# A change to a kernel

A Trainium2 kernel in Tile. Each change is traced through the code before it is run; then its result is given, and at the end why.

## The inputs

From the reference program:

~~~python
D_MODEL = 2048
BATCH = 1
SEQ = 1024
DEPTH = 1
GRID_W = 64
PLE_DIM = 256
D_ATTN = 1024
N_HEADS = 8
N_KV_HEADS = 2
HEAD_DIM = D_ATTN // N_HEADS
ROPE_THETA = 10000.0
Q_BLOCK = 128
D_SSM = 1024
SSM_GROUP = 16
N_SSM_GROUPS = D_SSM // SSM_GROUP
SSM_STATE = 64
DT_MIN = 0.001
DT_MAX = 0.1
D_MIX = D_ATTN + D_SSM
D_KV = N_KV_HEADS * HEAD_DIM
IN_SPLITS = (D_ATTN, D_KV, D_KV, D_ATTN, D_SSM, D_SSM)
D_IN = sum(IN_SPLITS)
EPS = 1e-6
kernel_name = "hybrid_gqa_axialrope_bis5_block"
~~~

The reference program's inputs, by name, type and shape:

~~~text
x: float32 [1, 1024, 2048]
p: float32 [1, 1, 1024, 256]
norm_mix: float32 [1, 2048]
w_in: float32 [1, 2048, 4608]
q_norm: float32 [1, 128]
k_norm: float32 [1, 128]
ssm_a_re: float32 [1, 2, 64, 64]
ssm_a_im: float32 [1, 2, 64, 64]
ssm_log_dt: float32 [1, 2, 64]
ssm_b_re: float32 [1, 2, 64, 64, 16]
ssm_b_im: float32 [1, 2, 64, 64, 16]
ssm_c_re: float32 [1, 2, 64, 16, 64]
ssm_c_im: float32 [1, 2, 64, 16, 64]
ssm_d: float32 [1, 1024]
w_glu: float32 [1, 1024, 2048]
b_glu: float32 [1, 2048]
w_out: float32 [1, 2048, 2048]
norm_ple: float32 [1, 2048]
w_ple_gate: float32 [1, 2048, 2048]
w_ple_proj: float32 [1, 256, 2048]
norm_final: float32 [2048]
~~~

## The kernel

This version passes the check below. Parts that the changes do not touch are left out, as marked.

~~~python
import math
from contextlib import ExitStack
import concourse.bass as bass
import concourse.tile as tile
from concourse import mybir
from concourse.masks import make_identity
from concourse._compat import with_exitstack
F32 = mybir.dt.float32
F32R = mybir.dt.float32r
I32 = mybir.dt.int32
ALU = mybir.AluOpType
AF = mybir.ActivationFunctionType
AX = mybir.AxisListType
SEQ = 1024
DM = 2048
KD = 16
HD = 128
NH = 8
NKV = 2
REP = NH // NKV
NG = 64
T = 8
C = 128
EPS = 1e-6
MAGIC = 12582912.0
# ... lines 26 to 30 left out
NPA, NPB = 60, 48
P_G, P_AR, P_AI, P_RHO, P_C = 0, 24, 40, 56, 57
P_E, P_W = 0, 24
class Lazy:
    def __init__(self, make):
        self.make, self.t = make, None
    def get(self):
        if self.t is None:
            self.t = self.make()
        return self.t
    def __getitem__(self, idx):
        return Lazy(lambda: self.get()[idx])
def ssm_params(nc, pool, are, aim, ldt, sgn, prm_a, prm_b):
    ops = []
    def g(a):
        return a.get() if isinstance(a, Lazy) else a
    def new(dt=F32):
        return Lazy(lambda: pool.tile([128, NG], dt, name="sp", tag="sp", bufs=28))
    def pair():
        return Lazy(lambda: pool.tile([128, 2, NG], F32, name="sq", tag="sq", bufs=10))
    def tt(a, b, op, out=None, eng=nc.vector):
        out = new() if out is None else out
        ops.append(lambda: eng.tensor_tensor(g(out), g(a), g(b), op))
        return out
    def mul(a, b, out=None):
        return tt(a, b, ALU.mult, out)
    def ts(a, s1, op0, s2=None, op1=None, out=None):
        out = new() if out is None else out
        if s2 is None:
            ops.append(lambda: nc.vector.tensor_scalar(g(out), g(a), s1, None, op0))
        else:
            ops.append(lambda: nc.vector.tensor_scalar(g(out), g(a), s1, s2, op0, op1))
        return out
    def stt(a, s, b, op0, op1, out=None):
        out = new() if out is None else out
        ops.append(lambda: nc.vector.scalar_tensor_tensor(g(out), g(a), s, g(b), op0, op1))
        return out
    def rnd(a):
        return ts(ts(a, MAGIC, ALU.add), -MAGIC, ALU.add)
    def horner(x, coefs):
        acc = ts(x, coefs[-1], ALU.mult)
        for c in coefs[-2::-1]:
            acc = stt(acc, c, x, ALU.add, ALU.mult)
        return acc
    def pow2(n):
        t = ts(n, 127.0, ALU.add, 8388608.0, ALU.mult)
        i = new(I32)
        ops.append(lambda: nc.vector.tensor_copy(g(i), g(t)))
        return Lazy(lambda: g(i).bitcast(F32))
    def exp_parts(x):
        n = rnd(ts(x, 1.0 / math.log(2.0), ALU.mult))
        r = stt(n, -LN2_HI, x, ALU.mult, ALU.add)
        r = stt(n, -LN2_LO, r, ALU.mult, ALU.add)
        p = horner(r, [1.0 / math.factorial(k) for k in range(1, 9)])
        n1 = ts(n, -126.0, ALU.max, 127.0, ALU.min)
        n2 = ts(tt(n, n1, ALU.subtract), -126.0, ALU.max, 127.0, ALU.min)
        return p, pow2(n1), pow2(n2)
    def both(a):
        return Lazy(lambda: g(a)[:, None, :].to_broadcast((128, 2, NG)))
    def cmul(a, b, eng=nc.vector):
        t1 = tt(a, both(b[:, 0]), ALU.mult, pair(), eng)
        t2 = tt(a, both(b[:, 1]), ALU.mult, pair(), eng)
        out = pair()
        tt(t1[:, 0], t2[:, 1], ALU.subtract, out[:, 0], eng)
        tt(t1[:, 1], t2[:, 0], ALU.add, out[:, 1], eng)
        return out
    def cols(part, j, step):
        return Lazy(lambda: prm_b.get()[part, :, j : j + step + 1 : step].rearrange("p g r -> p r g"))
    def copy(out, a, eng=nc.vector):
        ops.append(lambda: eng.tensor_copy(g(out), g(a)))
    def power(re, im, k, rot):
        pl = nc.gpsimd
        n = 1 << k
        if k == 0:
            ops.append(lambda: pl.memset(prm_a[:, :, re], 1.0))
            ops.append(lambda: pl.memset(prm_a[:, :, im], 0.0))
            for c, r in ((re, 0), (im, 1)):
                copy(prm_a[:, :, c + 1], rot[:, r], pl)
            return
        sh = (128, NG, n)
        src = [prm_a[:, :, c : c + n] for c in (re, im)]
        dst = [prm_a[:, :, c + n : c + 2 * n] for c in (re, im)]
        t = [prm_a[:, :, P_G + n * i : P_G + n * i + n] for i in range(2)]
        by = [Lazy(lambda i=i: g(rot[:, i])[:, :, None].to_broadcast(sh)) for i in range(2)]
        for o, x, op in ((0, 0, ALU.subtract), (1, 1, ALU.add)):
            tt(src[0], by[x], ALU.mult, t[0], pl)
            tt(src[1], by[1 - x], ALU.mult, t[1], pl)
            tt(t[0], t[1], op, dst[o], pl)
    x = ts(ldt, -250.0, ALU.max, 150.0, ALU.min)
    p, f1, f2 = exp_parts(x)
    dt = mul(stt(p, 1.0, f1, ALU.add, ALU.mult), f2)
    lre = ts(are, -1e-4, ALU.min)
    xa = ts(mul(lre, dt), -250.0, ALU.max)
    p, f1, f2 = exp_parts(xa)
    f = mul(f1, f2)
    em1 = tt(mul(f, p), ts(f, -1.0, ALU.add), ALU.add)
    rho = ts(em1, 1.0, ALU.add)
    th = mul(aim, dt)
    k = rnd(ts(th, 1.0 / math.pi, ALU.mult))
    r = stt(k, -PI1, th, ALU.mult, ALU.add)
    r = stt(k, -PI2, r, ALU.mult, ALU.add)
    r = stt(k, -PI3, r, ALU.mult, ALU.add)
    half = ts(k, 0.5, ALU.mult)
    d = tt(half, rnd(half), ALU.subtract)
    sg1 = stt(d, -8.0, d, ALU.mult, ALU.mult)
    sg = ts(sg1, 1.0, ALU.add)
    w = mul(r, r)
    u = pair()
    q = horner(w, [(-1.0) ** j / math.factorial(2 * j + 1) for j in range(1, 7)])
    sn = mul(stt(q, 1.0, r, ALU.add, ALU.mult), sg, u[:, 1])
    cm = horner(w, [(-1.0) ** j / math.factorial(2 * j) for j in range(1, 8)])
    cm1 = tt(mul(cm, sg), sg1, ALU.add)
    cs = ts(cm1, 1.0, ALU.add, out=u[:, 0])
    ph = u
    for _ in range(3):
        ph = cmul(ph, ph)
    rot = pair()
    copy(rot[:, 0], ph[:, 0])
    ts(ph[:, 1], sgn, ALU.mult, out=rot[:, 1])
    conj = pair()
    copy(conj[:, 0], ph[:, 0])
    ts(ph[:, 1], -1.0, ALU.mult, out=conj[:, 1])
    pl = nc.gpsimd
    for j in range(7):
        if j < 4:
            power(P_AR, P_AI, j, rot)
        else:
            power(P_G + 8, P_G + 16, j - 4, rot)
        if j < 6:
            rot = cmul(rot, rot, pl)
    ops.append(lambda: pl.tensor_scalar(prm_a[:, :, P_G : P_G + 8], prm_a[:, :, P_G + 16 : P_G + 24], -1.0, None, ALU.mult))
    lam = pair()
    l1 = tt(mul(em1, cs), cm1, ALU.add)
    li = mul(rho, sn, lam[:, 1])
    mul(rho, cs, lam[:, 0])
    den = tt(mul(lre, lre), mul(aim, aim), ALU.add)
    rden = new()
    ops.append(lambda: nc.vector.reciprocal(g(rden), g(den)))
    mul(tt(mul(l1, lre), mul(li, aim), ALU.add), rden, prm_a[:, :, P_C + 1])
    mul(tt(mul(li, lre), mul(l1, aim), ALU.subtract), rden, prm_a[:, :, P_C + 2])
    ts(prm_a[:, :, P_C + 2], -1.0, ALU.mult, out=prm_a[:, :, P_C])
    rho2 = mul(rho, rho)
    rho4 = mul(rho2, rho2)
    mul(rho4, rho4, prm_a[:, :, P_RHO])
    ops.append("table a")
    e0 = pair()
    ops.append(lambda: nc.vector.memset(g(e0[:, 0]), 1.0))
    ops.append(lambda: nc.vector.memset(g(e0[:, 1]), 0.0))
    e = e0
    fw, bw = slice(0, 64), slice(64, 128)
    for n in range(T + 1):
        if n < T:
            for part, t in ((fw, T - 1 - n), (bw, n)):
                copy(cols(part, P_W + t, 8), e[part])
        if n > 0:
            c = cmul(e, conj)
            for part, t in ((fw, T - n), (bw, n - 1)):
                copy(cols(part, P_E + 8 + t, 8), c[part])
        if n < T:
            e = cmul(e, lam) if n else lam
    for a, b in ((P_E + 16, P_E), (P_W, P_W + 16), (P_W + 8, P_W + 8)):
        ops.append(lambda a=a, b=b: nc.vector.tensor_scalar(
            prm_b.get()[:, :, b : b + 8], prm_b.get()[:, :, a : a + 8], -1.0, None, ALU.mult))
    ops.append("table b")
    return ops
class Kernel:
    NBIG = 33
    BUFS = {
        "W": 2, "tab": 1, "E": 1, "WT": 1, "r1": 1, "r2": 1, "vr": 1, "z": 1,
        "tz": 2, "tq": 2, "zz": 1, "t4": 1,
    }
    XRAW = ("tz", "tq", "zz", "t4")
    CYCLE = ("W", "W", "tab", "E", "WT", "r1", "r2", "vr", "z")
    W_DMA, W_SPLIT = 4, 2
    SSM_PERIOD = 13
    def __init__(self, ctx, tc, ins, out):
        self.tc, self.nc, self.ctx = tc, tc.nc, ctx
        self.i, self.out = ins, out
        def pool(name, **kw):
            return ctx.enter_context(tc.tile_pool(name=name, **kw))
        self.const = pool("const", bufs=1)
        self.big = pool("big", bufs=self.NBIG)
        self.wp = pool("wp", bufs=4)
        self.sm = pool("sm", bufs=1)
        self.ps = pool("ps", bufs=1, space=bass.MemoryType.PSUM)
        self.dr = pool("dr", bufs=1, space=bass.MemoryType.DRAM)
        self.ncyc = 0
        self.bgs, self.fq, self.nt, self.paced = [], [], 0, False
    def bg(self, gen):
        self.bgs.append(gen)
    def tick(self):
        self.nt += 1
        for g in list(self.bgs):
            try:
                next(g)
            except StopIteration:
                self.bgs.remove(g)
        if self.fq and self.fq[0][0] <= self.nt and (not self.paced or self.nt % 5 != 4):
            self.fill(*self.fq.pop(0)[1:])
    def drain(self):
        while self.bgs or self.fq:
            self.tick()
    def b4(self, name, shape=(128, SEQ), dt=F32):
        return self.big.tile(list(shape), dt, name=name, tag="big")
    def t2k(self, tag, shape=(128, 512), dt=F32):
        pool = self.sm if tag in self.XRAW else self.sp
        return pool.tile(list(shape), dt, name=tag, tag=tag, bufs=self.BUFS[tag])
    def cyc(self, tags=CYCLE):
        self.ncyc += 1
        return self.t2k(tags[(self.ncyc - 1) % len(tags)])
    def psA(self, name):
        return self.ps.tile([128, SEQ], F32, name=name, tag="A", bufs=2)
    def psC(self, name, shape=(128, 512)):
        return self.ps.tile(list(shape), F32, name=name, tag="C", bufs=4)
    @staticmethod
    def half(h):
        return slice(512 * h, 512 * h + 512)
    def split(self, H, L, src, scale=None):
        nc = self.nc
        if scale is None:
            nc.scalar.copy(H, src)
            nc.vector.tensor_tensor(L, src, H.bitcast(F32), ALU.subtract)
        else:
            nc.scalar.activation(H, src, AF.Copy, scale=scale)
            nc.vector.scalar_tensor_tensor(L, src, scale, H.bitcast(F32), ALU.mult, ALU.subtract)
    def split_pool(self, H, L, src):
        nc = self.nc
        nc.gpsimd.tensor_copy(H, src)
        nc.gpsimd.tensor_tensor(L, src, H.bitcast(F32), ALU.subtract)
    def rsqrt(self, ss, n, out, ev=None):
        nc = self.nc
        m = ss.shape[-1]
        w = self.t2k("tq", (128, 3, NH * T))
        v, r, t = w[:, 0, :m], w[:, 1, :m], w[:, 2, :m]
        if ev is None:
            nc.vector.tensor_scalar(v, ss, 1.0 / n, EPS, ALU.mult, ALU.add)
        else:
            for j in range(0, m, T):
                nc.vector.scalar_tensor_tensor(v[:, j : j + T], ss[:, j : j + T], 1.0 / n, ev, ALU.mult, ALU.add)
        nc.scalar.activation(r, v, AF.Sqrt)
        nc.vector.reciprocal(r, r)
        nc.vector.tensor_tensor(t, r, r, ALU.mult)
        nc.vector.tensor_tensor(t, t, v, ALU.mult)
        nc.vector.tensor_scalar(t, t, -0.5, 1.5, ALU.mult, ALU.add)
        nc.vector.tensor_tensor(out, r, t, ALU.mult)
    def colsum(self, sqs):
        pc = self.psC("cs")
        for i, sq in enumerate(sqs):
            for b in range(4):
                c, s = 4 * i + b, slice(128 * b, 128 * b + 128)
                self.nc.tensor.matmul(pc[:, c : c + 1], sq[:, s], self.ones[:, 0:1], start=True, stop=True)
        return pc[:, 0 : 4 * len(sqs)]
    def spread(self, cols):
        dg = self.t2k("tq", (128, 4, 128))
        for b in range(4):
            self.nc.vector.tensor_scalar(dg[:, b], self.ident, cols[:, b : b + 1], None, ALU.mult)
        return dg.rearrange("p b c -> p (b c)")
    def rows(self, dg):
        pc = self.psC("bc")
        self.nc.tensor.matmul(pc, self.ones, dg, start=True, stop=True)
        return pc
    def w_plan(self):
        q = []
        def tile_(w, nk):
            q.extend((w[:, 128 * j : 128 * min(j + 4, nk)], min(4, nk - j)) for j in range(0, nk, 4))
        w_in = self.i["w_in"]
        first = self.order[:2]
        for j in range(4):
            for kind, n in first:
                q.append((w_in[self.COL[kind] + n, :, self.half(j)], 4))
        for kind, n in self.order[2:]:
            tile_(w_in[self.COL[kind] + n], KD)
        self.w_end = len(q)
        for _ in range(2):
            for n in range(16):
                tile_(self.i["w_gate"][n], 16)
                tile_(self.i["w_proj"][n], 2)
        self.wq = q
        self.w_raw, self.w_hl = [], []
        self.wi = 0
    def w_dma(self):
        src, k = self.wq[len(self.w_raw)]
        raw = self.wp.tile([128, 512], F32, name="wraw", tag="wraw", bufs=3)
        self.nc.sync.dma_start(raw[:, : k * 128], src)
        self.w_raw.append(raw)
    def w_split(self):
        n = len(self.w_hl)
        k = self.wq[n][1]
        H = self.wp.tile([128, 4, 128], F32R, name="wH", tag="wH", bufs=4)
        L = self.wp.tile([128, 4, 128], F32R, name="wL", tag="wL", bufs=4)
        self.split(H[:, :k], L[:, :k], self.w_raw[n].rearrange("p (k m) -> p k m", m=128)[:, :k])
        self.w_raw[n] = None
        self.w_hl.append((H, L))
    def w_next(self):
        n = self.wi
        while len(self.w_raw) < min(n + self.W_DMA + 1, self.w_end):
            while len(self.w_hl) < len(self.w_raw) - 2:
                self.w_split()
            self.w_dma()
        while len(self.w_hl) < min(n + self.W_SPLIT + 1, self.w_end):
            self.w_split()
        self.wi += 1
        r = self.w_hl[n]
        self.w_hl[n] = None
        return r
    def sw_plan(self):
        self.su = []
        for w, pairs, k0 in (
            (self.i["w_glu"], [(n, n + 8) for n in range(8)], 0),
            (self.i["w_out"], [(2 * m, 2 * m + 1) for m in range(8)], 0),
            (self.i["w_out"], [(2 * m, 2 * m + 1) for m in range(8)], 8),
        ):
            for pr in pairs:
                self.su.append([w[n][:, 128 * k : 128 * k + 512] for n in pr for k in (k0, k0 + 4)])
        self.sr, self.shl, self.sg = {}, {}, 0
    def sw_dma(self, u, blocks):
        if u < len(self.su):
            for j in blocks:
                r = self.bk.tile([128, 512], F32, name="sraw", tag="sraw", bufs=6)
                self.nc.sync.dma_start(r, self.su[u][j])
                self.sr[u, j] = r
    def sw_sum(self, u, o, a, b, op):
        if o not in self.sr and isinstance(o[1], str):
            self.sr[o] = self.wp.tile([128, 512], F32, name="wraw", tag="wraw", bufs=3)
        eng = self.nc.vector if 18 <= u < 23 else self.nc.gpsimd
        eng.tensor_tensor(self.sr[o], self.sr[a], self.sr[b], op)
    def sw_prep(self, g):
        u, i = divmod(g, 7)
        if u >= len(self.su):
            return
        A11, A12, A21, A22, S1, S2 = ((u, j) for j in (0, 1, 2, 3, "s1", "s2"))
        src = (A11, A12, S2, A11, S1, A12, A22)[i]
        H = self.wp.tile([128, 4, 128], F32R, name="wH", tag="wH", bufs=4)
        L = self.wp.tile([128, 4, 128], F32R, name="wL", tag="wL", bufs=4)
        raw = self.sr[src].rearrange("p (k m) -> p k m", m=128)
        hp = self.ps.tile([128, 4, 128], F32, name="hp", tag="A", bufs=2)
# ... lines 367 to 370 left out
        if i == 0:
            self.sw_sum(u, S1, A21, A22, ALU.add)
            self.sw_sum(u, S2, S1, A11, ALU.subtract)
        elif i == 1:
            self.sw_sum(u, A11, A11, A21, ALU.subtract)
            del self.sr[A21]
        elif i == 2:
            self.sw_sum(u, A12, A12, S2, ALU.subtract)
            del self.sr[S2]
        elif i == 3:
            del self.sr[A11]
            self.sw_dma(u + 1, (0, 1))
        elif i == 4:
            del self.sr[S1]
        elif i == 5:
            del self.sr[A12]
            self.sw_dma(u + 1, (2, 3))
        else:
            del self.sr[A22]
    def sw_next(self):
        g = self.sg
        self.sg += 1
        for j in range(g, g + 4):
            if j not in self.shl:
                self.sw_prep(j)
        return self.shl.pop(g)
    def consts(self):
        nc, c = self.nc, self.const
        self.vec = c.tile([128, 80], F32, name="vec")
        nc.sync.dma_start(self.vec, self.i["vec"])
        self.g_mix = self.vec[:, 0:16]
        self.g_ple = self.vec[:, 16:32]
        self.g_fin = self.vec[:, 32:48]
        self.b_glu = self.vec[:, 48:64]
        self.g_q = self.vec[:, 64:65]
        self.g_k = self.vec[:, 65:66]
        self.ident = c.tile([128, 128], F32, name="ident")
        make_identity(nc, self.ident)
        self.ones = c.tile([128, 128], F32, name="ones")
        nc.gpsimd.memset(self.ones, 1.0)
        self.dT = c.tile([64, NG], F32, name="dT")
        self.rope_t = c.tile([128, 2, 64], F32, name="rope_t")
        self.Bm = []
        for j in range(2):
            t = c.tile([128, 2, 2, 48], F32, name=f"Bm{j}")
            nc.gpsimd.memset(t, 0.0)
            self.Bm.append(t)
        self.rq = c.tile([128, NH * T], F32, name="rq")
        self.rqs = c.tile([128, NH * T], F32, name="rqs")
        self.rk = c.tile([128, T], F32, name="rk")
        self.ev = c.tile([128, T], F32, name="ev")
        self.xsq = c.tile([128, SEQ], F32, name="xsq")
    def scratch(self):
        def d(name, shape=(128, SEQ)):
            return self.dr.tile(list(shape), F32, name=name)
        self.d_u = [d(f"d_u{n}", (T, 128, C)) for n in range(8)]
        self.d_y = [d(f"d_y{n}", (T, 128, C)) for n in range(8)]
        self.d_ga = [d(f"d_ga{n}") for n in range(8)]
        self.d_gs = [d(f"d_gs{n}") for n in range(8)]
        self.d_q = [d(f"d_q{n}") for n in range(NH)]
        self.d_k = [d(f"d_k{n}") for n in range(NKV)]
        self.d_v = [d(f"d_v{n}") for n in range(NKV)]
        self.d_o = [d(f"d_o{n}") for n in range(NH)]
        self.d_y2 = [d(f"d_y2_{n}") for n in range(8)]
        self.d_ms = [d(f"d_ms{n}") for n in range(8)]
        self.d_p = [d(f"d_p{n}") for n in range(KD)]
        self.d_h = [d(f"d_h{n}") for n in range(KD)]
        self.d_t = [[d(f"d_t{s}_{k}", (2, 128, SEQ)) for k in range(4)] for s in range(3)]
        self.d_pa = d("d_pa", (128, NG, NPA))
        self.d_pb = d("d_pb", (128, NG, NPB))
    def x_dma(self, k):
        if k >= KD:
            return
        xt = self.xp.tile([128, SEQ], F32, name="xraw", tag="xraw", bufs=5)
        for s in [self.half(0), self.half(1)] if k == 0 else [slice(0, SEQ)]:
            self.nc.sync.dma_start(xt[:, s], self.i["xT"][k][:, s])
        self.xraw.append(xt)
    def x_split(self, k):
        H = self.b4(f"hH{k}", dt=F32R)
        L = self.b4(f"hL{k}", dt=F32R)
        self.hH.append(H)
        self.hL.append(L)
        for s in [self.half(0), self.half(1)] if k == 0 else [slice(0, SEQ)]:
            self.split(H[:, s], L[:, s], self.xraw[k][:, s], self.g_mix[:, k : k + 1])
    def x_sq(self, k):
        nc = self.nc
        xt = self.xraw[k]
        self.xraw[k] = None
        if k == 0:
            nc.scalar.activation(self.xsq, xt, AF.Square)
            return
        sq = self.xp.tile([128, SEQ], F32, name="xq", tag="xq", bufs=2)
        nc.scalar.activation(sq, xt, AF.Square)
        nc.vector.tensor_tensor(self.xsq, self.xsq, sq, ALU.add)
    def x_rstd(self):
        self.rstd = self.xsq
        pc = self.colsum([self.xsq[:, self.half(h)] for h in range(2)])
        yield
        self.rsqrt(pc, DM, self.rk)
        self.nc.vector.tensor_scalar(self.ev, pc, EPS / DM, EPS * EPS, ALU.mult, ALU.add)
        dg = [self.spread(self.rk[:, 4 * h : 4 * h + 4]) for h in range(2)]
        for _ in range(4):
            yield
        for h in range(2):
            r = self.rows(dg[h])
            self.nc.vector.tensor_copy(self.xsq[:, self.half(h)], r)
        yield
    def mm_k(self, ps, w, kk, k):
        nc = self.nc
        H, L = w
        rH, rL = self.hH[k], self.hL[k]
        for h in range(2):
            s = self.half(h)
            nc.tensor.matmul(ps[h], H[:, kk, :], rH[:, s], start=(k == 0), stop=False)
            nc.tensor.matmul(ps[h], H[:, kk, :], rL[:, s], start=False, stop=False)
        for h in range(2):
            nc.tensor.matmul(ps[h], L[:, kk, :], rH[:, self.half(h)], start=False, stop=(k == KD - 1))
    def psA2(self, name):
        t = self.psA(name)
        return [t[:, 0:512], t[:, 512:1024]]
    def inproj(self, kind, n, ps=None):
        ps = self.psA2(f"z{kind}{n}") if ps is None else ps
        for k in range(KD):
            if k % 4 == 0:
                w = self.w_next()
            self.mm_k(ps, w, k % 4, k)
            self.tick()
        self.bg(getattr(self, "fin_" + kind)(n, ps))
    def evac(self, ps, h):
        z = self.t2k("tz")
        self.nc.vector.tensor_tensor(z, ps[h], self.rstd[:, self.half(h)], ALU.mult)
        return z, self.half(h)
    def fin_u(self, j, ps):
        for h in range(2):
            z, s = self.evac(ps, h)
            yield
            self.nc.sync.dma_start(
                self.d_u[j][4 * h : 4 * h + 4].rearrange("t f c -> f t c"), z.rearrange("p (t c) -> p t c", t=4)
            )
    def fin_gate(self, dst, ps):
        for h in range(2):
            z, s = self.evac(ps, h)
            self.nc.scalar.activation(z, z, AF.Silu)
            yield
            yield
            self.nc.sync.dma_start(dst[:, s], z)
    def fin_ga(self, j, ps):
        return self.fin_gate(self.d_ga[j], ps)
    def fin_gs(self, j, ps):
        return self.fin_gate(self.d_gs[j], ps)
    def fin_v(self, j, ps):
        nc = self.nc
        zs = [self.evac(ps, h) for h in range(2)]
        for _ in range(8):
            yield
        os_ = []
        for z, s in zs:
            pc = self.psC("vtr")
            for b in range(4):
                nc.tensor.transpose(pc[:, 128 * b : 128 * b + 128], z[:, 128 * b : 128 * b + 128], self.ident)
            o = self.t2k("tq")
            nc.scalar.copy(o, pc)
            os_.append((o, s))
            yield
        for o, s in os_:
            yield
            nc.sync.dma_start(self.d_v[j][:, s], o)
    def rope_ap(self, which, p, h):
        n = p.stop - p.start
        if p.start < 64:
            return self.rope_t[p, which, 0:16][:, None, :, None].to_broadcast((n, 4, 16, 8))
        a = self.rope_t[p, which, 32 * h : 32 * h + 32].rearrange("p (t j) -> p t j", t=4)
        return a[:, :, None, :].to_broadcast((n, 4, 16, 8))
    def rope(self, z, dst):
        nc = self.nc
        def v4(a):
            return a.rearrange("p (t b j) -> p t b j", t=4, j=8)
        t2 = self.t2k("t4", (128, SEQ))
        for a in range(4):
            b = a ^ 1
            nc.sync.dma_start(t2[32 * b : 32 * b + 32], z[32 * a : 32 * a + 32])
        for _ in range(4):
            yield
        for h in range(2):
            s = self.half(h)
            for p in (slice(0, 64), slice(64, 128)):
                nc.vector.tensor_tensor(v4(t2[p, s]), v4(t2[p, s]), self.rope_ap(1, p, h), ALU.mult)
                nc.vector.tensor_tensor(v4(z[p, s]), v4(z[p, s]), self.rope_ap(0, p, h), ALU.mult)
                yield
            nc.vector.tensor_tensor(z[:, s], z[:, s], t2[:, s], ALU.add)
        yield
        yield
        nc.sync.dma_start(dst, z)
    def evac_qk(self, ps, g):
        nc = self.nc
        z = self.t2k("zz", (128, SEQ))
        sq = [self.t2k("tq") for _ in range(2)]
        for h in range(2):
            nc.scalar.activation(z[:, self.half(h)], ps[h], AF.Copy, scale=g)
        for h in range(2):
            nc.scalar.activation(sq[h], ps[h], AF.Square)
        return z, sq
    def fin_q(self, j, ps):
        nc = self.nc
        z, sq = self.evac_qk(ps, self.g_q)
        yield
        yield
        thread = self.rope(z, self.d_q[j])
        for _ in range(7):
            next(thread)
            yield
        pc = self.colsum(sq)
        next(thread)
        yield
        nc.vector.tensor_copy(self.rq[:, T * j : T * j + T], pc)
        yield from thread
        if j == NH - 1:
            self.rsqrt(self.rq, HD, self.rqs, self.ev)
            nc.vector.tensor_scalar(self.rqs, self.rqs, HD ** -0.5, None, ALU.mult)
            nc.vector.tensor_scalar(self.rq, self.rqs, -1.0, None, ALU.mult)
    def fin_k(self, j, ps):
        nc = self.nc
        z, sq = self.evac_qk(ps, self.g_k)
        for _ in range(7):
            yield
        pc = self.colsum(sq)
        yield
        self.rsqrt(pc, HD, self.rk, self.ev)
        dg = [self.spread(self.rk[:, 4 * h : 4 * h + 4]) for h in range(2)]
        for _ in range(9):
            yield
        for h in range(2):
            s = self.half(h)
            nc.vector.tensor_tensor(z[:, s], self.rows(dg[h]), z[:, s], ALU.mult)
            yield
        yield
        yield from self.rope(z, self.d_k[j])
    def params(self, pool):
        nc = self.nc
        src = {}
        for k in ("a_re", "a_im", "ldt"):
            src[k] = pool.tile([128, NG], F32, name=k)
            nc.sync.dma_start(src[k], self.i[k])
        nc.sync.dma_start(self.dT[32:48], self.i["dT"])
        nc.sync.dma_start(self.rope_t, self.i["rope"])
        sgn = pool.tile([128, 1], F32, name="sgn")
        nc.gpsimd.memset(sgn[0:64], 1.0)
        nc.gpsimd.memset(sgn[64:128], -1.0)
        def table(cols):
            return pool.tile([128, NG, cols], F32, name="prm", tag="prm", bufs=1)
# ... lines 621 to 635 left out
    def ssm_load(self, b):
        sm, nc = self.sp, self.nc
        gs = slice(2 * b, 2 * b + 2)
        pa = sm.tile([128, 2, NPA], F32, name="pa", tag="pa", bufs=2)
        nc.sync.dma_start(pa, self.d_pa[:, gs])
        pb = sm.tile([128, 2, NPB], F32, name="pb", tag="pb", bufs=2)
        nc.sync.dma_start(pb, self.d_pb[:, gs])
        bc = sm.tile([128, 2, 4, 16], F32, name="bc", tag="bc", bufs=2)
        nc.sync.dma_start(bc, self.i["bc"][:, gs])
        return pa, pb, bc
    def ssm_outer(self, dst, xr, xi, p1, p2):
        gp = self.nc.gpsimd
        tmp = self.sp.tile([128, 2, 16, 16], F32, name="ot", tag="ot", bufs=1)
        d = dst.rearrange("p g r (t h) -> p g (r t) h", h=16)
        sh = (128, 2, 16, 16)
        for out, x, pw in ((d, xr, p1), (tmp, xi, p2)):
            gp.tensor_tensor(out, x[:, :, None, :].to_broadcast(sh), pw[:, :, :, None].to_broadcast(sh), ALU.mult)
        gp.tensor_tensor(d, d, tmp, ALU.add)
    def ssm_E(self, b, pa, pb, bc):
        nc, gp, sm = self.nc, self.nc.gpsimd, self.sp
        bb = sm.tile([128, 2, 2, 16], F32, name="bb", tag="bb", bufs=1)
        bt = sm.tile([128, 2, 2, 16], F32, name="bt", tag="ot", bufs=1)
# ... lines 658 to 670 left out
        E = self.t2k("E", (128, 2, 2, 128))
        self.ssm_outer(E, bb[:, :, 0], bb[:, :, 1], pb[:, :, P_E + 8 : P_E + 24], pb[:, :, P_E : P_E + 16])
        return E
    def ssm_W(self, b, pa, pb, bc):
        sm, nc = self.sp, self.nc
        W = self.t2k("W", (128, 2, 2, 128))
# ... lines 677 to 685 left out
        d0 = sm.tile([128, 2, C], F32, name="d0", tag="d0", bufs=1)
# ... lines 687 to 689 left out
    def ssm_WT(self, E):
        nc = self.nc
        tr = self.psC("etr", (128, 2, 2, 128))
        for ri in range(2):
            for g in range(2):
                nc.tensor.transpose(tr[:, ri, g, :], E[:, g, ri, :], self.ident)
        WT = self.t2k("WT", (128, 2, 2, 128))
        nc.scalar.copy(WT, tr)
        return WT
    def ssm_U(self, b):
        U = self.sp.tile([128, 2, C], F32, name="U", tag="U", bufs=2)
        j, g0 = b // 4, (b % 4) * 32
        for g in range(2):
            self.nc.sync.dma_start(U[:, g, :], self.d_u[j][:, g0 + 16 * g : g0 + 16 * g + 16, :])
        return U
    def ssm(self):
# ... lines 706 to 710 left out
        E = self.ssm_E(0, *ld[0])
        Wn = self.ssm_W(0, *ld[0])
        U = self.ssm_U(0)
        for _ in range(9):
            yield
        WT = self.ssm_WT(E)
# ... lines 717 to 719 left out
        def f(a):
            return a.rearrange("p g c -> p (g c)")
        def f4(a):
            return a.rearrange("p r (g c) -> p r g c", c=C)
        for b in range(nb):
# ... lines 725 to 727 left out
            V = self.psC("V", sh)
# ... lines 729 to 744 left out
            N = 2 * C
# ... lines 746 to 760 left out
            k0 = sm.tile([16, 2, 16], F32, name="k0", tag="k0", bufs=1)
# ... lines 762 to 766 left out
            ks = sm.tile([48, 2, T, 16], F32, name="ks", tag="ks", bufs=1)
# ... lines 768 to 770 left out
            if b + 1 < nb:
                E = self.ssm_E(b + 1, *ld[(b + 1) % 2])
# ... lines 773 to 777 left out
            S = self.t2k("vr", sh)
# ... lines 779 to 784 left out
            kd = self.dr.tile([16, 2, 240], F32, name="kd", tag="kd", bufs=3)
# ... lines 786 to 790 left out
            M = sm.tile([128, 2, 128], F32, name="M", tag="M", bufs=1)
# ... lines 792 to 801 left out
            if b + 1 < nb:
                WT = self.ssm_WT(E)
# ... lines 804 to 808 left out
            Y = self.psC("Y", (128, 2, C))
# ... lines 810 to 815 left out
            ys = sm.tile([128, 2, C], F32, name="ys", tag="ys", bufs=1)
# ... lines 817 to 822 left out
            if b + 1 < nb:
                U = Un
    def load_split(self, name, src, raw, pool=False):
        H, L = self.b4(name + "H", dt=F32R), self.b4(name + "L", dt=F32R)
# ... lines 827 to 837 left out
    def load_ga(self, h):
        ga = self.b4(f"ga{h}")
        self.nc.sync.dma_start(ga, self.d_ga[h])
        self.att[f"ga{h}"] = ga
    def attn_scores(self, b):
# ... lines 843 to 846 left out
        S = self.psA(f"S{h}_{t}")
# ... lines 848 to 856 left out
        mx = sm.tile([128, 4], F32, name="mx", tag="mx", bufs=6)
        return S, mx, col
    def attn_max(self, S, mx, col):
        nc = self.nc
        nc.vector.reduce_max(mx[:, 0:1], S, axis=AX.X)
        nc.vector.tensor_tensor(mx[:, 1:2], mx[:, 0:1], self.rq[:, col : col + 1], ALU.mult)
    def attn_exp(self, S, mx, col):
        P = self.b4(f"P{col}")
        self.nc.scalar.activation(
            P, S, AF.Exp, bias=mx[:, 1:2], scale=self.rqs[:, col : col + 1], accum_out=mx[:, 2:3]
        )
        return P, mx
    def attn_norm(self, P, mx):
        nc = self.nc
        nc.scalar.activation(P[:, 512:1024], P[:, 512:1024], AF.Copy, scale=mx[:, 3:4])
        nc.vector.tensor_scalar(P[:, 0:512], P[:, 0:512], mx[:, 3:4], None, ALU.mult)
    def attn_tr(self, P, PT, bi):
        nc = self.nc
        for hf in range(2):
            pc = self.psC("ptr", (128, 4, 128))
            for b in range(4):
                nc.tensor.transpose(pc[:, b], P[:, 512 * hf + 128 * b : 512 * hf + 128 * b + 128], self.ident)
            H, L = PT[hf]
            o = slice(128 * bi, 128 * bi + 128)
            nc.scalar.copy(H[:, :, o], pc)
            nc.vector.tensor_tensor(L[:, :, o], pc, H[:, :, o].bitcast(F32), ALU.subtract)
    def attn_pv(self, o, PT, h, hf):
        nc = self.nc
        vH, vL = self.att[f"v{h // REP}"]
        H, L = PT[hf]
        for k in range(4):
            kt = 4 * hf + k
            ks = slice(128 * kt, 128 * kt + 128)
            nc.tensor.matmul(o, vH[:, ks], H[:, k], start=(kt == 0), stop=False)
            nc.tensor.matmul(o, vH[:, ks], L[:, k], start=False, stop=False)
            nc.tensor.matmul(o, vL[:, ks], H[:, k], start=False, stop=(kt == 7))
    def attn_first(self):
        yield
        yield
        yield
        yield from self.load_split("k0", self.d_k[0], "zz")
        yield from self.load_split("q0", self.d_q[0], "t4")
        yield from self.load_split("v0", self.d_v[0], "zz")
        self.load_ga(0)
    def attn_next(self, h):
        if h % REP == 0:
            yield from self.load_split(f"k{h // REP}", self.d_k[h // REP], "zz", True)
            yield from self.load_split(f"v{h // REP}", self.d_v[h // REP], "t4", True)
        yield from self.load_split(f"q{h}", self.d_q[h], "zz" if h % 2 else "t4", True)
        self.load_ga(h)
    def attention(self):
        nc = self.nc
        NB = NH * T
        P, PT = {}, {}
        for b in range(NB + 4):
            if b < NB:
                h, t = b // T, b % T
                if t == 1 and h + 1 < NH:
                    self.bg(self.attn_next(h + 1))
                st = self.attn_scores(b)
            if 1 <= b <= NB:
                pm = P[b - 1]
                nc.vector.reciprocal(pm[1][:, 3:4], pm[1][:, 2:3])
            if b < NB:
                self.attn_max(*st)
            self.tick()
            c = b - 2
            if 0 <= c < NB:
                if c % 2 == 0:
                    PT[c // 2] = [
                        (self.b4("PTH", (128, 4, 256), F32R), self.b4("PTL", (128, 4, 256), F32R)) for _ in range(2)
                    ]
                self.attn_tr(P.pop(c)[0], PT[c // 2], c % 2)
            if 1 <= b <= NB:
                self.attn_norm(*P[b - 1])
            if b < NB:
                P[b] = self.attn_exp(*st)
            yield b
            c = b - 4
            if c >= 0:
                h, pr = c // T, (c % T) // 2
                if c % 2 == 0:
                    self.o_ps = self.psC("pv", (128, 256))
                self.attn_pv(self.o_ps, PT[c // 2], h, c % 2)
                if c % 2 == 1:
                    del PT[c // 2]
                    ga = self.att[f"ga{h}"]
                    s = slice(256 * pr, 256 * pr + 256)
                    nc.vector.tensor_tensor(ga[:, s], self.o_ps, ga[:, s], ALU.mult)
                    if pr == 3:
                        nc.sync.dma_start(self.d_o[h], ga)
            self.tick()
    def hl(self, name):
        return self.b4(name, (128, 2, 512), F32R)
    def put(self, X, key, src, gain=None, pool=False, wait=6):
        x = self.hl("st")
        self.nc.sync.dma_start(x[:, 1].bitcast(F32), src)
        self.fq.append((self.nt + wait, X, key, x, gain, pool))
    def fill(self, X, key, x, gain, pool):
        if pool:
            self.split_pool(x[:, 0], x[:, 1], x[:, 1].bitcast(F32))
        else:
            self.split(x[:, 0], x[:, 1], x[:, 1].bitcast(F32), gain)
        X[key] = (x[:, 0], x[:, 1])
    def y_prep(self, js, tiles):
        nc = self.nc
        for t, j in zip(tiles, js):
            nc.sync.dma_start(t.rearrange("p (t c) -> p t c", t=8), self.d_y[j].rearrange("t f c -> f t c"))
        for _ in range(5):
            yield
        for t in tiles:
            nc.scalar.activation(t, t, AF.Gelu_apprx_tanh)
        yield
        yield
        for t, j in zip(tiles, js):
            nc.sync.dma_start(self.d_y2[j][:, 0:512], t[:, 512:1024])
            nc.sync.dma_start(self.d_y2[j][:, 512:1024], t[:, 0:512])
    def t_make(self, s, src, four, k_wait, lag):
        gp = self.nc.gpsimd
        def src_parts(a, n):
            return [a] if n == 1 else [a[:, self.half(0)], a[:, self.half(1)]]
        for k in range(4):
            two = four()
            for i in range(2):
                for t, s_ in zip(two[i], src_parts(src[k + 4 * i], len(two[i]))):
                    self.nc.sync.dma_start(t, s_)
            b = [x for p in two for t in p for x in ([t] if len(p) == 2 else [t[:, self.half(0)], t[:, self.half(1)]])]
            for _ in range(k_wait):
                yield
            gp.tensor_tensor(b[0], b[1], b[0], ALU.subtract)
            yield
            gp.tensor_tensor(b[1], b[3], b[1], ALU.subtract)
            yield
            gp.tensor_tensor(b[3], b[3], b[0], ALU.subtract)
            yield
            gp.tensor_tensor(b[2], b[2], b[3], ALU.subtract)
            for _ in range(lag):
                yield
            for i in range(2):
                for t, d_ in zip(two[i], src_parts(self.d_t[s][k][i], len(two[i]))):
                    self.nc.sync.dma_start(d_, t)
    def four_cyc(self):
        return [[self.cyc(), self.cyc()] for _ in range(2)]
    def four_sm(self):
        return [[self.t2k(tag, (128, SEQ))] for tag in ("zz", "t4")]
# ... lines 1002 to 1015 left out
    def unit(self, X, thread, nxt, hook):
        nc = self.nc
        for i in range(7):
            H, L = self.sw_next()
# ... lines 1020 to 1030 left out
            if i == 3 and nxt is not None:
                next(nxt)
            hook(i)
    def later(self, n, *dmas):
        for _ in range(n):
            yield
        for dst, src in dmas:
            self.nc.sync.dma_start(dst, src)
    def u_glu(self, n):
# ... lines 1040 to 1042 left out
        def v(x):
            return x.rearrange("p (t c) -> p t c", t=4)
        def rev(x):
            return v(x)[:, ::-1, :]
        gs = self.bk.tile([128, SEQ], F32, name="cx", tag="cx", bufs=4)
        nc.sync.dma_start(gs, self.d_gs[n])
        ps = yield
        u1 = self.t2k("tz")
        nc.scalar.copy(u1, ps)
        ps = yield
# ... lines 1053 to 1055 left out
        ps = yield
        nc.vector.tensor_tensor(u1, ps, u1, ALU.add)
        ps = yield
        u2 = self.t2k("tz")
        nc.vector.tensor_tensor(u2, ps, u1, ALU.add)
        ps = yield
# ... lines 1062 to 1064 left out
        def half_1():
            yield
            nc.scalar.activation(g1, g1, AF.Sigmoid, bias=bg)
            yield
            nc.gpsimd.tensor_tensor(v(g1), v(g1), rev(gs[:, h1]), ALU.mult)
            for _ in range(5):
                yield
            nc.vector.tensor_tensor(v(gs[:, h1]), rev(u1), rev(g1), ALU.mult)
        def half_0():
            yield
            nc.scalar.activation(u2, u2, AF.Sigmoid, bias=bg)
            yield
            yield
            nc.vector.tensor_tensor(v(gs[:, h0]), rev(v0), rev(u2), ALU.mult)
            for _ in range(5):
                yield
            nc.sync.dma_start(self.d_ms[n], gs)
        self.bg(half_1())
        ps = yield
        nc.vector.tensor_tensor(u1, ps, u1, ALU.add)
        ps = yield
# ... lines 1086 to 1088 left out
    def u_out(self, m, src, dst, sq):
# ... lines 1090 to 1092 left out
        for j in range(2):
            t = self.bk.tile([128, SEQ], F32, name="cx", tag="cx", bufs=4)
            nc.sync.dma_start(t, src[2 * m + j])
            r.append(t)
        def add(x, h, u):
            nc.gpsimd.tensor_tensor(x[:, h], x[:, h], u, ALU.add)
        def done(x, h, ps):
            self.bg(close(x, h, ps))
# ... lines 1101 to 1116 left out
        ps = yield
# ... lines 1118 to 1120 left out
        ps = yield
        done(r[0], h0, ps)
        ps = yield
        nc.vector.tensor_tensor(u1, ps, u1, ALU.add)
        ps = yield
# ... lines 1126 to 1129 left out
        ps = yield
# ... lines 1131 to 1133 left out
        ps = yield
        done(r[0], h1, ps)
        self.bg(self.later(8, (dst[2 * m], r[0])))
        ps = yield
# ... lines 1138 to 1140 left out
    def mm_half(self, ps, nk, xs, each=None):
        nc = self.nc
        for k in range(nk):
            if k % 4 == 0:
                H, L = self.w_next()
# ... lines 1146 to 1156 left out
    def h_rstd(self):
        for _ in range(3):
            yield
        pc = self.colsum([self.xsq[:, self.half(h)] for h in range(2)])
        yield
        self.rsqrt(pc, DM, self.rk[:, 0:8])
        dg = [self.spread(self.rk[:, 4 * h : 4 * h + 4]) for h in range(2)]
        for _ in range(4):
            yield
        for h in range(2):
            self.nc.scalar.copy(self.xsq[:, self.half(h)], self.rows(dg[h]))
# ... lines 1168 to 1224 left out
    def p_load(self, hf, pT):
        raw = []
        for k in range(2):
            t = self.bk.tile([128, 512], F32, name="cx", tag="cx", bufs=4)
# ... lines 1229 to 1232 left out
        for k in range(2):
            H, L = (self.bk.tile([128, 512], F32R, name="sraw", tag="sraw", bufs=6) for _ in range(2))
# ... lines 1235 to 1237 left out
    def put_h(self, hg, hf, ks, wait=4):
        for k in ks:
            self.put(hg, k, self.d_h[k][:, self.half(hf)], self.g_ple[:, k : k + 1], wait=wait)
    def gate(self, hf, hg, nhg):
# ... lines 1242 to 1246 left out
        for n in range(16):
# ... lines 1248 to 1250 left out
            ho = self.bk.tile([128, 512], F32, name="cx", tag="cx", bufs=4)
# ... lines 1252 to 1255 left out
                self.put_h(nhg, 1, range(3 * n - 36, 3 * n - 33))
            if hf == 0 and n == 15:
                self.mm_half(pg, 16, hg, lambda k: k < 15 and self.put_h(nhg, 1, [9 + k // 2], wait=3))
            else:
                self.mm_half(pg, 16, hg)
            pp = self.psC("pp")
            self.mm_half(pp, 2, pT)
            hs.append(hp[:, n % 2])
            self.bg(self.fin_g(hf, n, pg, pp, ho, hs[n], acc))
        if hf == 1:
            self.drain()
        self.bg(self.finish(hf, hs, acc))
    def back(self, X):
        xT = [self.i["xT"][n] for n in range(KD)]
        stages = [
            (self.d_y2, self.u_glu),
            (self.d_o, lambda m: self.u_out(m, xT, self.d_p, False)),
            (self.d_ms, lambda m: self.u_out(m, self.d_p, self.d_h, True)),
        ]
        hg = {}
        self.paced = True
        units = [(s, u, stages[s][1](u)) for s in range(3) for u in range(8)]
        next(units[0][2])
        nX = {}
        for n, (s, u, thread) in enumerate(units):
            def hook(i):
                if n == 0 and i == 0:
                    self.put_product(X, 6, 0, self.d_y2)
                if u < 7:
                    if u == 6 and i == 6:
                        if s < 2:
                            self.put_product(nX, 0, s + 1, stages[s + 1][0])
                        else:
                            self.w_end = len(self.wq)
                            self.w_dma()
                            self.put_h(hg, 0, range(5))
                elif s < 2:
                    if i < 6:
                        self.put_product(nX, i + 1, s + 1, stages[s + 1][0], wait=8, share=True)
                else:
                    if i < 2:
                        if i == 1:
                            self.w_dma()
                            self.w_dma()
                        self.put_h(hg, 0, range(5 + 4 * i, 9 + 4 * i), wait=8)
                    elif i == 2:
                        self.put_h(hg, 0, [13], wait=8)
                    elif i == 5:
                        for _ in range(2):
                            self.w_split()
            if u == 1 and s < 2:
                self.bg(self.t_make(s + 1, stages[s + 1][0], self.four_sm, 14, 8))
            self.unit(X, thread, units[n + 1][2] if n + 1 < len(units) else None, hook)
            if u == 7:
                X, nX = nX, {}
        self.paced = False
        while self.bgs:
            self.tick()
        self.put_h(hg, 0, [14, 15], wait=3)
        nhg = {}
        self.gate(0, hg, nhg)
        self.gate(1, nhg, None)
    COL = {"q": 0, "k": 8, "v": 10, "ga": 12, "u": 20, "gs": 28}
    order = [("u", j) for j in range(8)]
    for _a, _b in zip(
        [("k", 0), ("k", 1), ("v", 0), ("v", 1)] + [("q", j) for j in range(NH)],
        [("ga", j) for j in range(8)] + [("gs", j) for j in range(4)],
    ):
        order += [_a, _b]
    order += [("gs", j) for j in range(4, 8)]
    def run(self):
        self.hH, self.hL, self.xraw, self.att = [], [], [], {}
        self.consts()
        self.scratch()
        self.w_plan()
        self.sw_plan()
        first = [self.psA2("zf0"), self.psA2("zf1")]
        xpool = self.tc.tile_pool(name="xp", bufs=1)
        self.xp = xpool.__enter__()
        self.w_dma()
        self.x_dma(0)
        self.w_dma()
        self.x_dma(1)
        self.x_dma(2)
        self.x_dma(3)
        self.w_split()
        self.x_split(0)
        self.w_split()
        self.x_split(1)
        self.x_sq(0)
        for k in range(KD):
            if k % 4 == 0:
                w = [self.w_next(), self.w_next()]
            for n in range(2):
                self.mm_k(first[n], w[n], k % 4, k)
            self.x_dma(k + 4)
            if k + 2 < KD:
                self.x_split(k + 2)
            if k + 1 < KD:
                self.x_sq(k + 1)
        xpool.__exit__(None, None, None)
        prm_pool = self.tc.tile_pool(name="prm", bufs=1)
        pool = prm_pool.__enter__()
        params = self.params(pool)
        next(params)
        third = [self.psC("zt0"), self.psC("zt1")]
        kind, j = self.order[2]
        for k in range(KD):
            if k % 4 == 0:
                w = self.w_next()
            self.mm_k(third, w, k % 4, k)
            if k == 10:
                self.bg(params)
            if k == 1:
                self.bg(self.x_rstd())
            if k == 8:
                for n in range(2):
                    self.bg(getattr(self, "fin_" + self.order[n][0])(self.order[n][1], first[n]))
            self.tick()
        self.bg(getattr(self, "fin_" + kind)(j, third))
        for i, (kind, j) in enumerate(self.order[3:]):
            if i == 5:
                assert params not in self.bgs
                prm_pool.__exit__(None, None, None)
                ssm_pool = self.tc.tile_pool(name="ssm", bufs=1)
                self.sp = ssm_pool.__enter__()
                self.ssm_gen = self.ssm()
                self.bg(self.ssm_gen)
            if i == len(self.order) - 4:
                assert self.ssm_gen not in self.bgs
                self.bg(self.attn_first())
                self.bg(self.y_prep((6, 7), [self.b4("y6"), self.b4("y7")]))
            elif i >= len(self.order) - 7:
                m = 2 * (i - len(self.order) + 7)
                self.bg(self.y_prep((m, m + 1), [self.t2k("zz", (128, SEQ)), self.t2k("t4", (128, SEQ))]))
            self.inproj(kind, j)
        self.drain()
        X = {}
        NB = NH * T
        for b in self.attention():
            if b == 3:
                tm = self.t_make(0, self.d_y2, self.four_cyc, 4, 4)
                self.bg(tm)
            elif b == NB - 6:
                assert tm not in self.bgs
                ssm_pool.__exit__(None, None, None)
                self.bk = self.ctx.enter_context(self.tc.tile_pool(name="bk", bufs=1))
                self.put_product(X, 0, 0, self.d_y2, pool=True, wait=2)
                self.sw_dma(0, range(4))
            elif b == NB - 4 or b == NB - 2:
                self.put_product(X, (b - NB + 6) // 2, 0, self.d_y2, pool=True, wait=2)
            elif b == NB:
                self.put_product(X, 3, 0, self.d_y2, wait=2)
            elif b == NB + 1:
                self.put_product(X, 4, 0, self.d_y2, wait=2)
            elif b == NB + 2:
                self.sw_prep(0)
            elif b == NB + 3:
                self.sw_prep(1)
        self.put_product(X, 5, 0, self.d_y2, wait=6)
        self.back(X)
        self.drain()
@with_exitstack
def kernel_body(ctx: ExitStack, tc: tile.TileContext, ins: dict, out: bass.AP):
    with tc.manual_schedule():
        Kernel(ctx, tc, ins, out).run()
def layout(inputs):
    import numpy as np
    a = {k: np.asarray(v) for k, v in inputs.items()}
    def tok(m):
        d = m.shape[-1]
        return m.reshape(C, T, d).transpose(2, 1, 0).reshape(d // 128, 128, SEQ)
    def w(m):
        k, n = m.shape
        return m.reshape(k // 128, 128, n // 128, 128).transpose(2, 1, 0, 3).reshape(n // 128, 128, k)
    def vec(v):
        return v.reshape(-1, 128).T
    def st(m):
        return m.transpose(0, 2, 1).reshape(128, NG)
    r = {}
    r["xT"] = tok(a["x"][0])
    r["pT"] = tok(a["p"][0, 0])
    r["w_in"] = w(a["w_in"][0])
    r["w_glu"] = w(a["w_glu"][0])
    r["w_out"] = w(a["w_out"][0])
    r["w_gate"] = w(a["w_ple_gate"][0])
    r["w_proj"] = w(a["w_ple_proj"][0])
    r["vec"] = np.concatenate(
        [
            vec(a["norm_mix"][0]),
            vec(a["norm_ple"][0]),
            vec(a["norm_final"]),
            vec(a["b_glu"][0]),
            vec(a["q_norm"][0]),
            vec(a["k_norm"][0]),
            np.zeros((128, 14), np.float32),
        ],
        axis=1,
    )
    r["dT"] = a["ssm_d"][0].reshape(NG, 16).T
    r["a_re"] = st(a["ssm_a_re"][0])
    r["a_im"] = st(a["ssm_a_im"][0])
    r["ldt"] = np.repeat(a["ssm_log_dt"][0][:, None, :], 64, axis=1).reshape(128, NG)
    b = lambda m: m.transpose(0, 2, 1, 3).reshape(128, NG, 16)
    c = lambda m: m.transpose(0, 3, 1, 2).reshape(128, NG, 16)
    r["bc"] = np.stack(
        [b(a["ssm_b_re"][0]), b(a["ssm_b_im"][0]), c(a["ssm_c_re"][0]), c(a["ssm_c_im"][0])], axis=2
    )
    inv = 10000.0 ** (-np.arange(32, dtype=np.float64) / 32)
    row = np.zeros((32, 64))
    row[:, :16] = inv[:, None] * np.arange(16)[None, :]
    colp = inv[:, None] * (np.arange(8)[:, None] + 8 * np.arange(8)[None, :]).reshape(1, 64)
    ang = np.concatenate([row, row, colp, colp], axis=0)
    sg = np.repeat(np.array([-1.0, 1.0, -1.0, 1.0]), 32)[:, None]
    r["rope"] = np.stack([np.cos(ang), np.sin(ang) * sg], axis=1).astype(np.float32)
    return {k: np.ascontiguousarray(v) for k, v in r.items()}
def unlayout(o):
    import numpy as np
    return np.ascontiguousarray(o.reshape(DM, T, C).transpose(2, 1, 0).reshape(1, SEQ, DM))
_INS = ["xT", "pT", "w_in", "w_glu", "w_out", "w_gate", "w_proj", "vec", "dT", "a_re", "a_im", "ldt", "bc", "rope"]
def kernel(**inputs):
    import concourse.bacc as _bacc
    import concourse.tile as _tile
    from concourse import mybir as _mybir
    from concourse.bass_utils import run_bass_kernel_spmd as _run
    laid = layout(inputs)
    nc = _bacc.Bacc("TRN2", target_bir_lowering=False, num_devices=1)
    arrays, aps = {}, {}
    for name in _INS:
        arr = laid[name]
        arrays[f"in_{name}_dram"] = arr
        aps[name] = nc.dram_tensor(
            f"in_{name}_dram", arr.shape, _mybir.dt.from_np(arr.dtype), kind="ExternalInput"
        ).ap()
    out = nc.dram_tensor("out_0_dram", (KD, 128, SEQ), _mybir.dt.float32, kind="ExternalOutput").ap()
    with _tile.TileContext(nc) as tc:
        kernel_body(tc, aps, out)
    r = _run(nc, [arrays], core_ids=[0])
    return unlayout(r.results[0]["out_0_dram"])
~~~

## The check

Each version is built for the chip and then run in the instruction-level simulator with its race detector on. The run must end, and the outputs must be finite and agree with the reference within bounds. A version can fail by a data race, a semaphore race, a deadlock, NaN or inf, wrong values, a read of memory that it has not written, or a refusal by the build. The simulator fills memory that was never written with NaN and refuses most reads of bytes that still belong to an earlier tile. Tile gives a tile its slot at its first write; tiles of one tag take their slots in the order in which the code first writes them, while other ready work may be reordered; a deadlock over slots is found when the kernel is built.

## Change 1, to the kernel above

~~~diff
--- before.py
+++ after.py
@@ -488,13 +488,15 @@
     def psA2(self, name):
         t = self.psA(name)
         return [t[:, 0:512], t[:, 512:1024]]
-    def inproj(self, kind, n, ps=None):
+    def inproj(self, kind, n, ps=None, at=()):
         ps = self.psA2(f"z{kind}{n}") if ps is None else ps
         for k in range(KD):
             if k % 4 == 0:
                 w = self.w_next()
             self.mm_k(ps, w, k % 4, k)
             self.tick()
+            if k in at:
+                next(at[k])
         self.bg(getattr(self, "fin_" + kind)(n, ps))
     def evac(self, ps, h):
         z = self.t2k("tz")
@@ -1373,6 +1375,8 @@
                     self.bg(getattr(self, "fin_" + self.order[n][0])(self.order[n][1], first[n]))
             self.tick()
         self.bg(getattr(self, "fin_" + kind)(j, third))
+        self.W_DMA, self.W_SPLIT = 5, 3
+        attn = self.attention()
         for i, (kind, j) in enumerate(self.order[3:]):
             if i == 5:
                 assert params not in self.bgs
@@ -1388,11 +1392,11 @@
             elif i >= len(self.order) - 7:
                 m = 2 * (i - len(self.order) + 7)
                 self.bg(self.y_prep((m, m + 1), [self.t2k("zz", (128, SEQ)), self.t2k("t4", (128, SEQ))]))
-            self.inproj(kind, j)
+            self.inproj(kind, j, at={13: attn} if i == len(self.order) - 4 else {})
         self.drain()
         X = {}
         NB = NH * T
-        for b in self.attention():
+        for b in attn:
             if b == 3:
                 tm = self.t_make(0, self.d_y2, self.four_cyc, 4, 4)
                 self.bg(tm)
~~~

### Trace

1. Hunks in order.
   - `inproj` gains `at=()` and, after `self.tick()`, `if k in at: next(at[k])`. It allocates nothing itself.
   - `self.W_DMA, self.W_SPLIT = 5, 3` is set after the third input projection. It touches tags `wraw` (3), `wH` (4) and `wL` (4), there and later in `mm_half`.
   - `attn = self.attention()` creates the generator early.
   - The last in-projection gets `at={13: attn}`. This moves block b=0 (tag A PSUM, `mx`, one `big` tile P0) between k=13 and k=14.
   - `for b in attn` resumes that generator.

2. Transition of the weight ring. After the last old-depth call, the next index is n with `len(w_raw)=n+4` and `len(w_hl)=n+2`.
   - The new target is n+6 raws. Raw n+4 needs the slot of raw n+1, already split.
   - Then n+2 < n+3, so split n+2 is issued, then raw n+5 into the slot of n+2.
   - The last loop reaches n+4 splits. H/L n+3 takes the slot of n-1, whose matmuls were issued before this `w_next`.

3. Steady trip: raw n+5 reuses raw n+2 (split), and split n+3 reuses n-1. H/L n to n+3 are live, exactly four. The paired call `[self.w_next(), self.w_next()]`, which would need a fifth, runs earlier with depth 2. The last trips are clipped by `w_end`.

4. Does the depth break the gate stage? At its first call three raws and two splits exist.
   - Raws 3 and 4 reuse 0 and 1, both split. Split 2 then comes before raw 5, and split 3 follows.
   - Splits 2 and 3 take slots of the last `sw` tiles, consumed by units already issued.
   - Later calls repeat step 3. Part of `mm_half` is left out, but the printed `H, L = self.w_next()` holds one pair per four k.

5. Which trip gets `at`? `order` has 8+24+4 = 36 entries, so i runs 0 to 32 and i=32 is `("gs", 7)`. `attn_first` joins `bgs` just before that call. By the check at k=13, fourteen ticks have run.

6. Are k0 and q0 written by then? `attn_first` yields three times, so k0 starts at tick 4. The `load_split` body is left out, so its yield count y must be bounded from printed use.
   - At b=25, `attn_next(4)` loads k1, v1 and q4 in sequence. Blocks 25 to 31 give two ticks each, 14 in all, before `attn_scores(32)` needs q4.
   - Hence 1+3y ≤ 14, so y ≤ 4. With the same y for `pool=False`, q0 finishes at tick 4+2y ≤ 12.
   - This is an inference across the `pool` argument, with two ticks to spare. v0 is first read at b=4, after `drain`.

7. `rq` and `rqs`: q7 is order entry 30. Its thread runs in entries 31 and 32, 16 ticks each, and ends with the `rqs` and negated `rq` writes. `gs7` is entry 35, so `attn_max` and `attn_exp` read final values.

8. PSUM. Tag A has two slots of two banks.
   - `zgs7` holds one, and S0 needs that of `zgs6`. `fin_gate` evacuates half 0 at the first tick and half 1 at the third, long before k=13.
   - S0's accumulation flags act in its own banks, so `zgs7`'s open group keeps its bits; the Trainium skill's PSUM page limits a clear to the output's bank and quadrants.
   - S1 needs the slot of S0 or of `zgs7`: S0's readers are issued in block 0, those of `zgs7` in `drain` before the generator resumes.

9. `big` has 33 slots, with 32 held by `hH` and `hL`. After k=13 of the last projection 28 are finished with, so 29 are available. y6, y7, three H/L pairs, `ga0` and P0 need at most 10. P0's slot depends only on earlier matmuls.

10. Does queue order close a cycle? S0 waits for splits issued earlier, exp waits for S0 and the maximum, and k=14 matmuls wait only for earlier weight splits. Nothing waits on a later instruction.

11. Resumption: the loop misses b=0, but its body acts first at b=3. The rest of block 0 is only `tick`, since c=-4. `attn_next(1)` still starts at b=1, and ticks from b=3 to NB-6 are unchanged for `tm`. The `ssm` assertion precedes this call, and its pool stays open until NB-6.

12. Weighing: no fault found. The riskiest access is S0's read of q0 at k=13, closed through the 14-tick bound of `attn_next(4)`, with hidden yields the residual risk. The forecast is a pass.

Verdict before the run: it passes the check (chance of passing: 87 in 100).

### Result

The version passed the check. It also gave the right result on a Trainium2 chip.

## Why change 1 passed

A near version deadlocked:

~~~text
DeadlockException: Deadlock detected!
Tile wH_263 (needed by I-265, InstTensorCopy from kernel.py::251) is waiting for a slot of tag 'wH' (without tag= or offset=, a tile's tag is its name) of pool 'wp' (bufs=4); all of that tag's slots are held by wH_226, wH_236, wH_251, wH_257.
Tile xraw_321 (needed by I-322, InstDMACopy from kernel.py::446) is waiting for a slot of tag 'xraw' (without tag= or offset=, a tile's tag is its name) of pool 'xp' (bufs=5); all of that tag's slots are held by xraw_220, xraw_222, xraw_224, xraw_279, xraw_300.
If the tiles on a line above must be live at the same time, raise bufs= for their tag or give some of them another tag.
[cut]
~~~

From that version to this one:

~~~diff
--- before.py
+++ after.py
@@ -202,5 +202,5 @@
     XRAW = ("tz", "tq", "zz", "t4")
     CYCLE = ("W", "W", "tab", "E", "WT", "r1", "r2", "vr", "z")
-    W_DMA, W_SPLIT = 5, 3
+    W_DMA, W_SPLIT = 4, 2
     SSM_PERIOD = 13
     def __init__(self, ctx, tc, ins, out):
@@ -1376,4 +1376,5 @@
             self.tick()
         self.bg(getattr(self, "fin_" + kind)(j, third))
+        self.W_DMA, self.W_SPLIT = 5, 3
         attn = self.attention()
         for i, (kind, j) in enumerate(self.order[3:]):
~~~

Deeper weight prefetch could most easily break on the four `wH`/`wL` slots. The opening loop takes two units before any matmul on them: `w = [self.w_next(), self.w_next()]`. With `W_DMA, W_SPLIT = 4, 2`, the second call (n=1) stops at four splits, 0 to 3. At depth 5, 3 it needs split 4, whose slot is freed by the matmuls of unit 0 or 1; those are issued after the pair, and from k=2 on they need `x_split` copies that are queued on ScalarE behind split 4.

The near version had the deep setting from the class onward. Its message fits: `wH_263` is a fifth tile, with `wH_226`, `wH_236`, `wH_251` and `wH_257` holding every slot. The `xraw_321` line is likely a consequence: later `x_split` and `x_sq` work sits behind the stuck copy on ScalarE.

The passing version keeps the class constant at 4, 2 and runs `self.W_DMA, self.W_SPLIT = 5, 3` only after the paired calls and the third projection. From there each `w_next` is followed by its matmuls, so split n+3 reuses the slot of n-1. The rule, that a tile waits for a slot of its tag, comes from the message and the code. The early `next(at[k])` block also passed, its `rqs`/`rq` writes already issued.

The trace in hindsight. Step 3 decided it: the paired call "would need a fifth" and "runs earlier with depth 2"; the near run shows exactly that. Steps 2 and 4 recount correctly.

Step 7 has one false detail: the q7 thread "runs in entries 31 and 32". `fin_q` has 2+7+1 yields plus the last 2 of `rope`'s 10, 12 in all, so it ends at the 13th tick of entry 31. The conclusion stands with more margin.

Step 6 rested on left-out `load_split` and a guess that its yields match for both `pool` values; step 4 rested partly on left-out `mm_half`. The pass in the simulator and the right result on the chip settle that q0 is ready at k=13, though not the yield count.

To carry over. When a prefetch depth is raised over a fixed number of slots, find every place that takes several units before issuing their readers, count the live tiles there, and check that the new depth starts after it.
